# A change to a kernel

A Trainium2 kernel in Tile for eight cores. Each change is traced through the code before it is run; then its result is given, and at the end why.

## The inputs

From the reference program:

~~~python
D_MODEL = 2048
BATCH = 1
SEQ = 512
DEPTH = 1
N_META = 16
D_MIX = D_MODEL
ATTN_WIDTH = D_MIX // 2
MLSTM_WIDTH = D_MIX - ATTN_WIDTH
ATTN_HEAD_DIM = 64
ATTN_HEADS = ATTN_WIDTH // (2 * ATTN_HEAD_DIM)
ATTN_V_DIM = 2 * ATTN_HEAD_DIM
ROPE_THETA = 10000.0
Q_BLOCK = 128
PAD_LEN = Q_BLOCK - N_META
MLSTM_HEADS = 4
MLSTM_V_DIM = MLSTM_WIDTH // MLSTM_HEADS
MLSTM_QK_DIM = MLSTM_V_DIM // 2
MLSTM_CHUNK = 64
CONV_WIDTH = 4
FORGET_BIAS_INIT = 3.0
PEER_HEADS = 8
PEER_N_KEYS = 128
PEER_N_EXPERTS = PEER_N_KEYS * PEER_N_KEYS
PEER_SUB_DIM = 128
PEER_KEY_DIM = 2 * PEER_SUB_DIM
PEER_TOPK = 16
PEER_TOK_BLOCK = 128
EPS = 1e-6
NEG = -1e30
IN_SIZES = (
    ATTN_HEADS * 2 * ATTN_HEAD_DIM,
    ATTN_HEADS * 2 * ATTN_HEAD_DIM,
    ATTN_HEADS * ATTN_V_DIM,
    MLSTM_HEADS * MLSTM_QK_DIM,
    MLSTM_HEADS * MLSTM_QK_DIM,
    MLSTM_HEADS * MLSTM_V_DIM,
    MLSTM_HEADS * MLSTM_V_DIM,
    MLSTM_HEADS,
    MLSTM_HEADS,
)
IN_COLS = sum(IN_SIZES)
def setup_float32(seed: int = 0) -> dict:
    key = jax.random.key(0)
    ks = jax.random.split(key, 18)
    f32 = jnp.float32
    nrm = lambda k, shape, scale: scale * jax.random.normal(k, shape, f32)
    return {
        'x': nrm(ks[0], (BATCH, SEQ, D_MODEL), 1.0),
        'meta_tokens': nrm(ks[1], (N_META, D_MODEL), 1.0),
        'norm_mix_w': 1.0 + nrm(ks[2], (DEPTH, D_MODEL), 0.02),
        'w_in': nrm(ks[3], (DEPTH, D_MODEL, IN_COLS), D_MODEL ** -0.5),
        'attn_lambda_qk': nrm(ks[4], (DEPTH, 4, ATTN_HEAD_DIM), 0.1),
        'attn_subln_w': 1.0 + nrm(ks[5], (DEPTH, ATTN_V_DIM), 0.02),
        'mlstm_conv_w': nrm(ks[6], (DEPTH, CONV_WIDTH, 2 * MLSTM_HEADS * MLSTM_QK_DIM), CONV_WIDTH ** -0.5),
        'mlstm_conv_b': nrm(ks[7], (DEPTH, 2 * MLSTM_HEADS * MLSTM_QK_DIM), 0.02),
        'mlstm_i_b': nrm(ks[8], (DEPTH, MLSTM_HEADS), 0.1),
        'mlstm_f_b': FORGET_BIAS_INIT + nrm(ks[9], (DEPTH, MLSTM_HEADS), 0.5),
        'mlstm_norm_w': 1.0 + nrm(ks[10], (DEPTH, MLSTM_WIDTH), 0.02),
        'w_out': nrm(ks[11], (DEPTH, D_MIX, D_MODEL), D_MIX ** -0.5),
        'norm_ffn_w': 1.0 + nrm(ks[12], (DEPTH, D_MODEL), 0.02),
        'peer_w_q': nrm(ks[13], (DEPTH, D_MODEL, PEER_HEADS * PEER_KEY_DIM), D_MODEL ** -0.5),
        'peer_sub_keys': nrm(ks[14], (DEPTH, PEER_HEADS, 2, PEER_N_KEYS, PEER_SUB_DIM), PEER_SUB_DIM ** -0.5),
        'peer_u': nrm(ks[15], (DEPTH, PEER_N_EXPERTS, D_MODEL), D_MODEL ** -0.5),
        'peer_v': nrm(ks[16], (DEPTH, PEER_N_EXPERTS, D_MODEL), D_MODEL ** -0.5),
        'norm_final_w': 1.0 + nrm(ks[17], (D_MODEL,), 0.02),
    }
def setup_float32(seed=0):
    import zlib
    import numpy as np
    out = dict(_drawn_inputs(seed))
    spreads = {}
    factors = {'norm_mix_w': 2.743,
     'attn_lambda_qk': 8.0,
     'attn_subln_w': 5.126,
     'mlstm_conv_b': 8.0,
     'mlstm_i_b': 64.0,
     'mlstm_norm_w': 8.0,
     'norm_ffn_w': 8.0,
     'peer_w_q': 6.42,
     'peer_sub_keys': 6.43,
     'peer_u': 7.066,
     'peer_v': 6.408,
     'norm_final_w': 8.004}
    for name, (base, spread) in spreads.items():
        noise = np.random.default_rng([zlib.crc32(name.encode()), seed]).standard_normal(out[name].shape)
        drawn = base * np.exp(spread * noise) if base else spread * noise
        out[name] = __import__('jax').numpy.asarray(drawn.astype(out[name].dtype))
    for name, factor in factors.items():
        out[name] = (out[name] * factor).astype(out[name].dtype)
    return out
def setup_inputs():
    return {k: jnp.asarray(v).astype(jnp.bfloat16) for k, v in setup_float32(0).items()}
~~~

## The kernel

This version passes the check below. Parts that the changes do not touch are left out, as marked.

~~~python
import math
import ml_dtypes
import numpy as np
import concourse.bass as bass
import concourse.tile as tile
from concourse import mybir
from concourse.kernels.custom_comms.mesh import (
    tile_mesh_allgather_device,
    tile_mesh_alltoall_device,
    tile_mesh_reducescatter_device,
)
F = mybir.dt.float32
B = mybir.dt.bfloat16
H = mybir.dt.float16
# ... lines 15 to 17 left out
AX = mybir.AxisListType
RG = [list(range(8))]
# ... lines 20 to 43 left out
    two = np.concatenate([np.eye(64), np.eye(64)], 0).astype(np.float32)
    blk = (p[:, None] // 8 == p[None, :] // 8).astype(np.float32)
    cm = np.where(p[None, :] > p[:, None], -1e30, 0.0).astype(np.float32)
# ... lines 47 to 53 left out
def kernel(tc, ins, outs, dbg=None):
    nc = tc.nc
    te, ve, se, ge, sy = nc.tensor, nc.vector, nc.scalar, nc.gpsimd, nc.sync
# ... lines 57 to 60 left out
    z1d = nc.dram_tensor("z1d", [8, 528], F)
    pid = nc.partition_id()
    hd = pid // 2
    AO, BO, CO = 0, 65536, 131072
# ... lines 65 to 67 left out
        tc.tile_pool(name="ps", bufs=1, space=bass.MemoryType.PSUM) as psp,
    ):
# ... lines 70 to 73 left out
        def ps(kind, dt=F):
            n = 512 if dt == F else 1024
            cnt[0] += 1
            return psp.tile([128, n], dt, name=f"ps{cnt[0]}", tag=kind, bufs=NB[kind])
        alt = [0]
        def acc():
            alt[0] += 1
            return ps("z" if alt[0] % 2 else "at")
# ... lines 82 to 88 left out
        def rsqrt(dst, src, scale):
            se.activation(dst, src, AF.Sqrt, bias=epsT[0:dst.shape[0]], scale=scale)
            ve.reciprocal(dst, dst)
# ... lines 92 to 95 left out
        identF = bump("identF", [128, 128], F)
        identB = bump("identB", [128, 128], B)
        identH = bump("identH", [128, 128], H)
        blk = bump("blk", [128, 128], F)
        onesF = bump("onesF", [128, 128], F)
        onesB = bump("onesB", [128, 128], B)
        vT = bump("vT", [128, 48], F)
        cmB = bump("cmB", [128, 128], B)
        lut = bump("lut", [128, 256], F)
        epsT = bump("epsT", [128, 1], F)
# ... lines 106 to 110 left out
        winQ = sb("winQ", [128, 16, 256], B, AO)
        X = sb("X", [128, 2, 16, 528], H, AO + 8448)
        xlo, xhi = X[:, 0], X[:, 1]
        winM = sb("winM", [128, 16, 128], B, AO + 42240)
        winG = sb("winG", [128, 16, 8], B, AO + 46336)
        ZA = sb("ZA", [8, 528], F, AO + 46592)
        Zg = sb("Zg", [8, 64], F, AO + 48704)
        winN = sb("winN", [128, 16, 384], B, AO + 50240)
        diag = sb("diag", [128, 4, 128], H, AO + 62528)
        mAll = sb("mAll", [128, 8, 528], H, AO)
        lamt = sb("lamt", [128, 256], B, AO + 64576)
# ... lines 122 to 125 left out
        ftmp = sb("ftmp", [128, 128], F, BO + 21248)
        xmt = sb("xmt", [128, 16, 16], F, BO + 21760)
        cur[0] = C2
        rsbc = bump("rsbc", [128, 528], F)
        rcos = bump("rcos", [128, 528], F)
        rsin = bump("rsin", [128, 528], F)
        zr = [bump(f"zr{i}", [128, 528], F) for i in range(2)]
        zt = [bump(f"zt{i}", [128, 528], F) for i in range(2)]
        cmT = bump("cmT", [128, 128], F)
        mpre = bump("mpre", [128, 532], H)
        qr = bump("qr", [128, 528], F)
        kr = bump("kr", [128, 528], F)
        rowS = bump("rowS", [1, 528], F)
        rowM = sb("rowM", [1, 528], F, C2 + 4224)
        rowI = bump("rowI", [1, 528], F)
        R = sb("R", [33, 528], F, C2 + 2112)
        onesN = bump("onesN", [1, 128], F)
        dg = [sb(f"dg{i}", [128, 5, 128], B, BO + 22784 + 1280 * i) for i in range(2)]
        rsl = bump("rsl", [128, 2, 8], F)
        rsh = bump("rsh", [128, 8], B)
        prq = bump("prq", [128, 2, 4], F)
        vmhi = bump("vmhi", [128, 5, 258], H)
        vmlo = bump("vmlo", [128, 5, 256], H)
        osig = bump("osig", [128, 4, 128], F)
        subw = bump("subw", [128, 128], F)
        subB = bump("subB", [128, 128], B)
        mnw = bump("mnw", [128, 128], B)
        m16 = bump("m16", [128, 528], H)
        Pt = [bump(f"P{i}", [128, 2, 528], H) for i in range(2)]
        At = [bump(f"A{i}", [128, 528], H) for i in range(4)]
        ATt = [bump(f"AT{i}", [128, 5, 128], H) for i in range(2)]
        Wt = [bump(f"W{i}", [128, 512], F) for i in range(2)]
        dgm = bump("dgm", [128, 4, 128], F)
        SW = bump("SW", [128, 5, 512], H)
        mix = bump("mix", [128, 4, 260], F)
        junk = bump("junk", [128, 512], B)
        gb = bump("gb", [1, 4], F)
        gbB = bump("gbB", [1, 4], B)
        ssqp = bump("ssqp", [128, 5, 4], F)
        rs5 = tiny("rs5", 8)
        nrs = tiny("nrs", 8)
        ccol = tiny("ccol", 8)
        emt = tiny("emt", 4)
        lam = tiny("lam", 4)
        ssa = tiny("ssa", 4)
        mxs = [[tiny(f"mx{t}{c}", 4) for c in range(2)] for t in range(4)]
        Zs = [tiny(f"Z{t}", 8) for t in range(4)]
        rzs = [tiny(f"rz{t}", 2) for t in range(4)]
        dens = [tiny(f"den{t}", 1) for t in range(4)]
# ... lines 175 to 210 left out
        pv = ps("tp", B)
# ... lines 212 to 220 left out
        ge.memset(vmhi[:, 4], 0.0)
        ge.memset(vmlo[:, 4], 0.0)
        ge.memset(vmhi[:, :, 256:258], 1.0)
        ge.memset(SW[:, 4], 0.0)
        for i in range(2):
            ge.memset(ATt[i][:, 4], 0.0)
        ge.memset(mpre[:, 0:3], 0.0)
        ge.memset(mix[:, :, 257:260], 0.0)
        def xtrans(k):
            p, kk = divmod(k, 4)
            px = ps("tp", B)
            for t in range(4):
                te.transpose(px[:, t * 128:t * 128 + 128], xnp[p][:, t, kk * 128:(kk + 1) * 128], identB[:])
            se.activation(xhi[:, k, 16:528], px[:, 0:512], AF.Copy, scale=vT[:, k:k + 1])
            ve.scalar_tensor_tensor(xlo[:, k, 16:528], px[:, 0:512], vT[:, k:k + 1], xhi[:, k, 16:528], ALU.mult, ALU.subtract)
            t = kk
            se.activation(junk[:], xnp[p][:, t], AF.Square, accum_out=ssqp[:, t, p:p + 1])
        def metatrans():
            pxm = ps("tp", B)
            for k in range(16):
                te.transpose(pxm[:, k * 16:k * 16 + 16], xm[:, k * 128:(k + 1) * 128], identB[0:16, 0:16])
            ve.tensor_tensor(xmt[:], pxm[:, 0:256].rearrange("p (k t) -> p k t", k=16), vT[:, 0:16, None].to_broadcast([128, 16, 16]), ALU.mult)
            ve.tensor_copy(xhi[:, :, 0:16], xmt[:])
            ve.tensor_tensor(xlo[:, :, 0:16], xmt[:], xhi[:, :, 0:16], ALU.subtract)
            for p in range(4):
                xp = xm[:, p * 512:(p + 1) * 512]
                ve.scalar_tensor_tensor(junk[0:16], xp, 1.0, xp, ALU.mult, ALU.mult, accum_out=ssqp[0:16, 4, p:p + 1])
            pv = ps("tp", B)
            te.transpose(pv[:, 0:21], vec[0:21, :], identB[0:21, 0:21])
            ve.tensor_copy(vT[:, 16:37], pv[:, 0:21])
        zq, zk = ps("z"), ps("z")
        xtrans(0)
        for k in range(17):
            if k < 15:
                xtrans(k + 1)
            if k == 13:
                metatrans()
            for off, z in ((0, zq), (128, zk)):
                if k < 16:
# ... lines 260 to 482 stand in the diff
                 AO, AO + 4096, AO + 8192, AO + 12288, CO]
        u3 = ins["peer_u"][0].rearrange("(e p) d -> e p d", p=128)
        uss = {}
        def uload(e):
# ... lines 487 to 492 stand in the diff
            us = uss.pop(e)
            for hf in range(2):
                rot[0] += 1
                pu = ps(("z", "at")[rot[0] % 2], B)
                for k in range(8):
                    kk = hf * 8 + k
                    te.transpose(pu[:, k * 128:(k + 1) * 128], us[:, kk * 128:(kk + 1) * 128], identB[:])
                dst = uT[e][:, hf * 8:hf * 8 + 8]
                src = pu[:].rearrange("p (k e) -> p k e", k=8)
                if engs[hf] == "a":
                    se.copy(dst, src)
                else:
                    ve.tensor_copy(dst, src)
            if e in after:
# ... lines 507 to 581 stand in the diff
        x1T = sb("x1T", [128, 16, 64], F, C2 + 16512)
        t1 = sb("t1", [128, 16, 64], F, C2 + 20608)
        lob = [sb(f"lob{i}", [128, 4, 64], F, C2 + 24704 + 1024 * i) for i in range(2)]
        sq = sb("sq", [128, 16, 64], B, C2 + 26752)
        own = sb("own", [128, 16, 64], H, C2 + 28800)
        x1h = sb("x1h", [128, 16, 64], H, C2 + 30848)
        wq = sb("wq", [128, 16, 256], B, C2 + 32896)
        h2 = [sb(f"h2{i}", [128, 8, 8, 64], H, C2 + 41088 + 8192 * i) for i in range(2)]
        x1n = sb("x1n", [64, 2048], H, C2 + 57472)
        keyT = sb("keyT", [128, 2, 128], F, C2 + 61568)
        keyN = sb("keyN", [128, 2, 128], B, C2 + 62592)
        rsm = sb("rsm", [64, 4], F, C2 + 64128)
# ... lines 594 to 600 stand in the diff
        tile_mesh_alltoall_device(tc, mixr[:], mix[:], "R (S j) a f -> S (a j) R f", replica_groups=RG)
        hold = sy.dma_start(scr[:], mixr[0:1, 7, 0:16])
        behind[0] = hold.ins
# ... lines 604 to 609 stand in the diff
                sy.dma_start(wq[:], ins["peer_w_q"][0].rearrange("(k p) c -> p k c", p=128))
            ve.tensor_tensor(rsm[:], mixr[:, 0::2, 256], mixr[:, 1::2, 256], ALU.add)
            rsqrt(rsm[:], rsm[:], 1.0 / 256)
            for h in range(4):
                blk_ = mixr[:, 2 * h:2 * h + 2, 128:256]
                if h % 2:
                    se.activation(blk_, blk_, AF.Copy, scale=rsm[:, h:h + 1])
                else:
                    ve.tensor_scalar(blk_, blk_, rsm[:, h:h + 1], None, ALU.mult)
            def mixtrans(hf):
                pm_ = ps("at")
                for r in range(8):
                    te.transpose(pm_[:, r * 64:(r + 1) * 64], mixr[:, r, hf * 128:(hf + 1) * 128], identF[0:64, 0:64])
                src = pm_[:].rearrange("p (k t) -> p k t", k=8)
                hi = mixT[:, hf * 8:hf * 8 + 8, 0:64]
# ... lines 625 to 639 stand in the diff
                        for k in range(k0, k0 + 8):
# ... lines 641 to 656 stand in the diff
            ve.reciprocal(pss[:, 64:128], rsv[:])
            for i in range(2):
                hs = slice(i * 8, i * 8 + 8)
                ve.tensor_tensor(own[:, hs], t1[:, hs], pss[:, None, 64:128].to_broadcast([128, 8, 64]), ALU.mult)
            with tc.collective(replica_groups=RG, shared_outs=[h2[0][:], h2[1][:]], sems=2) as cc:
                for i in range(2):
                    cc.remote_dma_broadcast_einops(h2[i][:], own[:, i * 8:i * 8 + 8], remote_sem=cc.sems[i], repeat="R p k t -> S p R k t")
                for i in range(2):
                    cc.wait_inc(cc.sems[i], 16, acquire=[h2[i][:]])
            for e in range(8, 12):
                utrans(e, "av")
            for hf in range(2):
                pr = ps("tp", H)
                for k in range(8):
                    te.transpose(pr[0:64, k * 128:(k + 1) * 128], x1h[:, hf * 8 + k], identH[:])
                se.copy(x1n[:, hf * 1024:(hf + 1) * 1024], pr[0:64, :])
            pk = ps("tp", B)
            for s in range(2):
                te.transpose(pk[:, s * 128:(s + 1) * 128], keyN[:, s], identB[:])
            ve.tensor_copy(keyT[:], pk[:, 0:256].rearrange("p (s n) -> p s n", s=2))
            for e in range(12, 16):
                utrans(e, "av")
        S0 = C2 + 36992
        S1 = C2 + 60544
        qT = sb("qT", [128, 2, 512], F, C2)
        ssb = sb("ssb", [128, 4, 2, 128], F, C2 + 4096)
        Aact = sb("Aact", [128, 16, 512], B, C2 + 8320)
        OH1 = [sb(f"OH1{i}", [128, 128, 16], H, C2 + 24704 + 4096 * i) for i in range(2)]
        iotC = sb("iotC", [128, 128, 16], H, CO)
        OH2 = [sb(f"OH2{i}", [128, 128, 16], H, CO + 4096 + 4096 * i) for i in range(2)]
        cand = sb("cand", [128, 2, 256], F, S0)
        lk = sb("lk", [128, 2, 16, 16], F, S0 + 2048)
        rta = [sb(f"rta{i}", [128, 3, 2, 16], H, C2 + 57472 + 1536 * i) for i in range(2)]
# ... lines 690 to 707 left out
        hold = sy.dma_start(scr2[:], h2[1][0:1, 7, 7, 0:16])
# ... lines 709 to 727 left out
            pz = ps("tp")
# ... lines 729 to 770 left out
                pp = ps("tp")
# ... lines 772 to 784 left out
                pg = ps("tp")
# ... lines 786 to 817 left out
        fin = [sb(f"fin{t}", [128, 8, 256], B, AO + 4096 * t) for t in range(4)]
# ... lines 819 to 841 left out
        def final_b(t):
            s1, s2 = s12[t][:, 0:1], s12[t][:, 1:2]
            pf2 = ps("tp")
# ... lines 845 to 850 left out
            else:
                parts = [fin[t][:, 2 * h:2 * h + 2] for h in range(4)]
                with tc.collective(replica_groups=RG, shared_outs=parts, sems=4) as cc:
# ... lines 854 to 859 left out
        with tc.manual_schedule(engines={mybir.EngineType.PE, mybir.EngineType.Activation, mybir.EngineType.DVE}):
# ... lines 861 to 881 left out
~~~

## The check

Each version is built for the chip and then run in the instruction-level simulator with its race detector on. The run must end, and the outputs must be finite and agree with the reference within bounds. A version can fail by a data race, a semaphore race, a deadlock, NaN or inf, wrong values, a read of memory that it has not written, or a refusal by the build. The simulator fills memory that was never written with NaN and refuses most reads of bytes that still belong to an earlier tile. Tile gives a tile its slot at its first write; tiles of one tag take their slots in the order in which the code first writes them, while other ready work may be reordered; a deadlock over slots is found when the kernel is built.

## Change 1, to the kernel above

~~~diff
--- before.py
+++ after.py
@@ -260,223 +260,17 @@
                     te.matmul(z[:], winQ[:, k, off:off + 128], xhi[:, k, 16:528], start=k == 0, stop=False)
                 if k > 0:
                     te.matmul(z[:], winQ[:, k - 1, off:off + 128], xlo[:, k - 1, 16:528], start=False, stop=k == 16)
+        for j in range(4):
+            ve.tensor_scalar(diag[:, j], identF[:], vT[:, 32 + j:33 + j], None, ALU.mult)
+        ve.tensor_copy(gb[:, 0:1], gbB[:, 0:1])
+        ve.tensor_scalar(gb[:, 1:2], gbB[:, 1:2], -1.0, None, ALU.mult)
+        ve.tensor_scalar(nrs[:, 5:6], vT[:, 36:37], 0.5, None, ALU.mult)
+        ve.tensor_copy(cmB[:], ftmp[:])
         ve.tensor_reduce(rs5[:, 0:5], ssqp[:], AX.X, ALU.add)
         rsqrt(rs5[:, 0:5], rs5[:, 0:5], 1.0 / 2048)
-        se.copy(zr[0][:, 16:528], zq[:])
-        ve.tensor_copy(zr[1][:, 16:528], zk[:])
-        ve.tensor_copy(rsh[:, 0:5], rs5[:, 0:5])
-        ve.tensor_copy(rsl[:, 0, 0:5], rsh[:, 0:5])
-        ve.tensor_tensor(rsl[:, 1, 0:5], rs5[:, 0:5], rsl[:, 0, 0:5], ALU.subtract)
-        for i in range(2):
-            for t in range(5):
-                ve.tensor_scalar(dg[i][:, t], identB[:], rsl[:, i, t:t + 1], None, ALU.mult)
-        for i, sc in enumerate((0.125, -0.125)):
-            ve.tensor_scalar(prq[:, i], rs5[:, 0:4], sc, None, ALU.mult)
-        def rotate(i, n0):
-            for b in range(4):
-                sy.dma_start(zt[i][b * 32:b * 32 + 32, n0:528], zr[i][(b ^ 1) * 32:(b ^ 1) * 32 + 32, n0:528])
-        rotate(0, 16)
-        def gatecols():
-            pgx, km = ps("tp"), ps("at")
-            mine = bass.ds(pid * 64 + 16, 64)
-            for k in range(16):
-                te.matmul(pgx[0:8, 0:128], winG[:, k], X[:, :, k, mine], start=k == 0, stop=False)
-            for k in range(16):
-                te.matmul(pgx[0:8, 128:160], winG[:, k], X[:, :, k, 0:16], start=False, stop=k == 15)
-            for k in range(16):
-                te.matmul(km[:, 0:32], winQ[:, k, 128:256], X[:, :, k, 0:16], start=k == 0, stop=k == 15)
-            se.copy(Zg[:], pgx[0:8, 64:128])
-            ve.tensor_tensor(Zg[:], pgx[0:8, 0:64], Zg[:], ALU.add)
-            tile_mesh_allgather_device(tc, ZA[:, 16:528].rearrange("p (r t) -> p r t", r=8), Zg[:], "R p t -> S p R t", replica_groups=RG)
-            se.copy(ZA[:, 0:16], pgx[0:8, 144:160])
-            ve.tensor_tensor(ZA[:, 0:16], pgx[0:8, 128:144], ZA[:, 0:16], ALU.add)
-            se.copy(zr[1][:, 0:16], km[:, 16:32])
-            ve.tensor_tensor(zr[1][:, 0:16], km[:, 0:16], zr[1][:, 0:16], ALU.add)
-            rotate(1, 0)
-        def rsbcast():
-            pb, pb2 = ps("tp"), ps("tp")
-            for i in range(2):
-                te.matmul(pb[:], onesB[:], dg[i][:, 0:4].rearrange("p t n -> p (t n)"), start=i == 0, stop=i == 1)
-            for i in range(2):
-                te.matmul(pb2[:, 0:16], onesB[:], dg[i][:, 4, 0:16], start=i == 0, stop=i == 1)
-            se.copy(rsbc[:, 16:528], pb[:])
-            se.copy(rsbc[:, 0:16], pb2[:, 0:16])
-        def rope():
-            for i, dst in enumerate((qr, kr)):
-                n0 = 0 if i else 16
-                ge.tensor_tensor(zr[i][:, n0:], zr[i][:, n0:], rcos[:, n0:], ALU.mult)
-                ve.tensor_tensor(zt[i][:, n0:], zt[i][:, n0:], rsin[:, n0:], ALU.mult)
-                if i:
-                    ve.tensor_tensor(zt[i][:], zt[i][:], zr[i][:], ALU.add)
-                    ve.tensor_tensor(dst[:], zt[i][:], rsbc[:], ALU.mult)
-                else:
-                    ve.tensor_tensor(dst[:, n0:], zt[i][:, n0:], zr[i][:, n0:], ALU.add)
-        ve.tensor_copy(cmB[:], ftmp[:])
-        ve.tensor_copy(gb[:, 0:1], gbB[:, 0:1])
-        ve.tensor_scalar(gb[:, 1:2], gbB[:, 1:2], -1.0, None, ALU.mult)
-        rowC = R[0:1, :]
-        def gaterows():
-            ge.memset(R[:], 0.0)
-            sy.dma_start(z1d[:], ZA[:])
-            hold = sy.dma_start(rowS[:], z1d[bass.ds(4 + hd, 1), :])
-            sy.dma_start(rowI[:], z1d[bass.ds(hd, 1), :])
-            ve.tensor_tensor(rowS[:], rowS[:], rsbc[0:1, :], ALU.mult)
-            se.activation(rowS[:], rowS[:], AF.Softplus, scale=-1.0, bias=gb[:, 1:2])
-            ge.tensor_tensor(rowI[:], rowI[:], rsbc[0:1, :], ALU.mult)
-            ve.tensor_tensor_scan(rowM[:], onesF[0:1, 0:1].to_broadcast([1, 528]), rowS[:], 0.0, ALU.mult, ALU.add)
-            ve.scalar_tensor_tensor(rowC, rowI[:], gb[:, 0:1], rowM[:], ALU.add, ALU.add)
-            ve.tensor_tensor_scan(rowI[:], rowC, rowC, -3.0e38, ALU.max, ALU.max)
-            ve.tensor_tensor(R[32:33, :], rowM[:], rowI[:], ALU.subtract)
-            return hold
-        neglam = lam[:, 3:4]
-        def scores(t):
-            nx = (t + 1) * 128
-            P, Z = Pt[t % 2], Zs[t]
-            segs = [(0, 16 + nx)] if t < 3 else [(0, 400), (400, 528)]
-            banks = {}
-            def raw(c):
-                cs = slice(c * 64, c * 64 + 64)
-                for si in reversed(range(len(segs))):
-                    lo, hi = segs[si]
-                    banks[c, si] = ps("at")
-                    te.matmul(banks[c, si][:, 0:hi - lo], qr[cs, 16 + t * 128:144 + t * 128], kr[cs, lo:hi], start=True, stop=si != len(segs) - 1)
-            def soft(c):
-                mx = mxs[t][c]
-                last = len(segs) - 1
-                n = segs[last][1] - segs[last][0]
-                te.matmul(banks[c, last][:, n - 128:n], identB[:], cmB[:], start=False, stop=True)
-                for si, (lo, hi) in enumerate(segs):
-                    ve.tensor_reduce(mx[:, si:si + 1], banks[c, si][:, 0:hi - lo], AX.X, ALU.max)
-                if last:
-                    ve.tensor_tensor(mx[:, 0:1], mx[:, 0:1], mx[:, 1:2], ALU.max)
-                ve.tensor_tensor(mx[:, 2:3], mx[:, 0:1], prq[:, 1, t:t + 1], ALU.mult)
-                for si, (lo, hi) in enumerate(segs):
-                    se.activation(P[:, c, lo:hi], banks[c, si][:, 0:hi - lo], AF.Exp, bias=mx[:, 2:3], scale=prq[:, 0, t:t + 1],
-                                  accum_out=Z[:, 2 * c + si:2 * c + si + 1])
-                if last:
-                    ve.tensor_tensor(Z[:, 2 * c:2 * c + 1], Z[:, 2 * c:2 * c + 1], Z[:, 2 * c + 1:2 * c + 2], ALU.add)
-            def fin():
-                rz, A_ = rzs[t], At[t]
-                ve.reciprocal(rz[:], Z[:, 0:4:2])
-                ve.tensor_tensor(rz[:, 1:2], rz[:, 1:2], neglam, ALU.mult)
-                n = 144 + t * 128
-                ve.tensor_scalar(P[:, 1, 0:n], P[:, 1, 0:n], rz[:, 1:2], None, ALU.mult)
-                ve.scalar_tensor_tensor(A_[:, 0:n], P[:, 0, 0:n], rz[:, 0:1], P[:, 1, 0:n], ALU.mult, ALU.add)
-            return raw, soft, fin
-        po = []
-        def atrans(t):
-            A_, AT = At[t], ATt[t % 2]
-            pt = ps("tp", H)
-            te.transpose(pt[:, 512:640], A_[:, 0:128], identH[:])
-            for j in range(t + 1):
-                te.transpose(pt[:, j * 128:(j + 1) * 128], A_[:, 16 + j * 128:144 + j * 128], identH[:])
-            se.copy(AT[0:16, 4], pt[0:16, 512:640])
-            se.copy(AT[:, 0:t + 1], pt[:, 0:t * 128 + 128].rearrange("p (j q) -> p j q", q=128))
-        def pvmm(t):
-            if not po:
-                po.append(ps("z"))
-            ts_ = slice(t * 128, (t + 1) * 128)
-            AT = ATt[t % 2]
-            for n_, j in enumerate([4] + list(range(t + 1))):
-                te.matmul(po[0][:, ts_], AT[:, j], vmhi[:, j, 0:128], start=n_ == 0, stop=False)
-                te.matmul(po[0][:, ts_], AT[:, j], vmlo[:, j, 0:128], start=False, stop=n_ == t + 1)
-            se.activation(junk[:, 0:128], po[0][:, ts_], AF.Square, accum_out=ssa[:, t:t + 1])
-        mp = []
-        def mproj(lo, hi):
-            if not mp:
-                mp.extend((ps("z"), ps("at")))
-            a, b = mp
-            for k in range(lo, hi):
-                te.matmul(a[:], winM[:, k], xhi[:, k, 16:528], start=k == 0, stop=k == 15)
-            if hi == 16:
-                for k in range(16):
-                    te.matmul(b[:, 0:16], winM[:, k], xhi[:, k, 0:16], start=k == 0, stop=k == 15)
-                ve.tensor_tensor(mpre[:, 19:531], a[:], rsbc[:, 16:528], ALU.mult)
-                ve.tensor_tensor(mpre[:, 3:19], b[:, 0:16], rsbc[:, 0:16], ALU.mult)
-        def conv():
-            th, y = zr[0], zt[0]
-            a, b = ps("z"), ps("tp")
-            for j in range(4):
-                te.matmul(a[:], diag[:, j], mpre[:, 16 + j:528 + j], start=j == 0, stop=j == 3)
-            for j in range(4):
-                te.matmul(b[:, 0:16], diag[:, j], mpre[:, j:16 + j], start=j == 0, stop=j == 3)
-            for o, src in ((slice(0, 16), b[:, 0:16]), (slice(16, 528), a[:])):
-                se.activation(th[:, o], src, AF.Tanh, scale=0.5, bias=nrs[:, 5:6])
-                ve.tensor_scalar(y[:, o], src, vT[:, 36:37], None, ALU.add)
-            ve.scalar_tensor_tensor(m16[:], th[:], 1.0, y[:], ALU.add, ALU.mult)
-            tile_mesh_allgather_device(tc, mAll[:], m16[:], "R p n -> S p R n", replica_groups=RG)
-        mob = []
-        def nmo(t):
-            if not mob:
-                mob.append(ps("z"))
-            a = mob[0][:, t * 128:(t + 1) * 128]
-            for k in range(16):
-                te.matmul(a, xhi[:, k, 16 + t * 128:144 + t * 128], winN[:, k, 256:384], start=t == 0 and k == 0, stop=t == 3 and k == 15)
-            if t == 3:
-                for u in range(4):
-                    b = mob[0][:, u * 128:(u + 1) * 128]
-                    se.activation(osig[:, u], b, AF.Tanh, scale=nrs[:, u:u + 1])
-                    ve.scalar_tensor_tensor(osig[:, u], osig[:, u], 1.0, mnw[:], ALU.add, ALU.mult)
-        def nv(t):
-            a = ps("z")
-            w = slice(0, 128) if t == 4 else slice(16 + t * 128, 144 + t * 128)
-            for k in range(16):
-                te.matmul(a[:, 0:256], xhi[:, k, w], winN[:, k, 0:256], start=k == 0, stop=k == 15)
-            n = 16 if t == 4 else 128
-            rr = rs5[0:n, t:t + 1]
-            se.activation(vmhi[0:n, t, 0:256], a[0:n, 0:256], AF.Copy, scale=rr)
-            ve.scalar_tensor_tensor(vmlo[0:n, t], a[0:n, 0:256], rr, vmhi[0:n, t, 0:256], ALU.mult, ALU.subtract)
-        def swtile(st):
-            ns, c0 = (16, 0) if st == 4 else (128, st * 128)
-            N = 512 - c0
-            W = Wt[st % 2]
-            bias = ccol[0:ns, st:st + 1]
-            if st == 4:
-                se.activation(W[0:16, :], rsbc[0:16, 16:528], AF.Exp, bias=bias)
-            else:
-                se.activation(W[:, 0:128], dgm[:, st], AF.Exp, bias=bias)
-                if N > 128:
-                    se.activation(W[:, 128:N], rsbc[:, c0 + 144:528], AF.Exp, bias=bias)
-            pq = ps("at")
-            kcol = slice(0, 128) if st == 4 else slice(16 + c0, 144 + c0)
-            te.matmul(pq[:, 0:N], mAll[:, bass.ds(2 * hd + 1, 1), kcol].rearrange("p o n -> p (o n)"),
-                      mAll[:, bass.ds(2 * hd, 1), 16 + c0:528].rearrange("p o n -> p (o n)"), start=True, stop=True)
-            ve.scalar_tensor_tensor(SW[0:ns, st, c0:512], pq[0:ns, 0:N], 0.25 * 128.0 ** -0.5, W[0:ns, 0:N], ALU.mult, ALU.mult)
-        def numer(t):
-            pn = ps("at")
-            ts_ = slice(t * 128, (t + 1) * 128)
-            for n_, s in enumerate([4] + list(range(t + 1))):
-                te.matmul(pn[:, 0:129], SW[:, s, ts_], vmhi[:, s, 128:257], start=n_ == 0, stop=False)
-                te.matmul(pn[:, 0:128], SW[:, s, ts_], vmlo[:, s, 128:256], start=False, stop=n_ == t + 1)
-            den = dens[t]
-            ve.tensor_scalar(den[:], pn[:, 128:129], -1.0, emt[:, t:t + 1], ALU.mult, ALU.max)
-            ve.tensor_tensor(den[:], den[:], pn[:, 128:129], ALU.max)
-            ve.reciprocal(den[:], den[:])
-            se.activation(junk[:, 128:256], pn[:, 0:128], AF.Square, scale=den[:], accum_out=mix[:, t, 256:257])
-            ve.scalar_tensor_tensor(mix[:, t, 128:256], pn[:, 0:128], den[:], osig[:, t], ALU.mult, ALU.mult)
-        for j in range(4):
-            ve.tensor_scalar(diag[:, j], identF[:], vT[:, 32 + j:33 + j], None, ALU.mult)
-        ve.tensor_scalar(nrs[:, 0:4], rs5[:, 0:4], 0.5, None, ALU.mult)
-        ve.tensor_scalar(mnw[:], mnw[:], 0.5, None, ALU.mult)
-        ve.tensor_scalar(nrs[:, 5:6], vT[:, 36:37], 0.5, None, ALU.mult)
-        ve.tensor_scalar(subw[:], subB[:], 0.8, None, ALU.mult)
-        l4 = lamt[:].rearrange("p (a b d) -> p a b d", a=2, b=2)
-        lprod = ftmp[:].rearrange("p (a d) -> p a d", a=2)
-        ve.tensor_tensor(lprod, l4[:, :, 0], l4[:, :, 1], ALU.mult)
-        ve.tensor_reduce(lam[:, 0:2], lprod, AX.X, ALU.add)
-        se.activation(lam[:, 0:2], lam[:, 0:2], AF.Exp)
-        ve.tensor_tensor(lam[:, 2:3], lam[:, 1:2], lam[:, 0:1], ALU.subtract)
-        ve.tensor_scalar(neglam, lam[:, 2:3], -0.2, None, ALU.add)
         wout = [sb(f"wout{k}", [128, 2048], B, BO + 4096 * k) for k in range(16)]
         wo = ins["w_out"][0].rearrange("(k p) c -> k p c", p=128)
         scrB = tiny("scrB", 16, H)
-        def wrest():
-            hold = sy.dma_start(scrB[0:1, :], mAll[0:1, 7, 512:528])
-            with tc.issue_after(hold.ins):
-                for k in list(range(11, 16)) + list(range(7)):
-                    sy.dma_start(wout[k][:], wo[k])
-                for e in range(8):
-                    uload(e)
         uslot = [4, 5, 6, 7, 8, 9, 12, 13, 10, 11, 14, 15, 0, 1, 2, 3]
         uT = [sb(f"uT{e}", [128, 16, 128], B, AO + 4096 * uslot[e]) for e in range(16)]
         stage = [CO, CO + 4096, CO + 8192, AO + 42240, AO, AO + 4096, AO + 8192, AO + 12288, CO, CO + 4096, CO + 8192,
@@ -487,6 +281,9 @@
             us = sb(f"us{e}", [128, 2048], B, stage[e])
             sy.dma_start(us[:], u3[e])
             uss[e] = us
+        def wload(ks):
+            for k in ks:
+                sy.dma_start(wout[k][:], wo[k])
         rot, behind = [0], [None]
         after = {0: [8], 1: [9], 2: [10], 4: [11], 5: [12], 6: [13], 7: [14], 8: [15]}
         def utrans(e, engs):
@@ -507,75 +304,293 @@
                 with tc.issue_after(behind[0]):
                     for n_ in after[e]:
                         uload(n_)
-        with tc.manual_schedule(engines={mybir.EngineType.PE}):
-            gatecols()
-            mproj(0, 8)
-            rsbcast()
-            rope()
-            mproj(8, 16)
-            hold = gaterows()
+        neglam = lam[:, 3:4]
+        rowC = R[0:1, :]
+        segs3 = ((0, 400), (400, 528))
+        banks, mob, po, pns, pqs_, nvs = {}, [], [], {}, {}, {}
+        def rotate(i, n0):
+            for b in range(4):
+                eng = (se if b % 2 else sy) if i == 0 else sy
+                eng.dma_start(zt[i][b * 32:b * 32 + 32, n0:528], zr[i][(b ^ 1) * 32:(b ^ 1) * 32 + 32, n0:528])
+        def raw(t):
+            q = lambda c: qr[c * 64:c * 64 + 64, 16 + t * 128:144 + t * 128]
+            k = lambda c, lo, hi: kr[c * 64:c * 64 + 64, lo:hi]
+            if t < 3:
+                for c in range(2):
+                    banks[t, c] = ps("at")
+                    te.matmul(banks[t, c][:, 0:144 + t * 128], q(c), k(c, 0, 144 + t * 128), start=True, stop=False)
+                return
+            banks[3, 2] = ps("at")
+            for c in range(2):
+                banks[3, c] = ps("at")
+                o = slice(c * 128, c * 128 + 128)
+                te.matmul(banks[3, 2][:, o], q(c), k(c, 400, 528), start=True, stop=False)
+                te.matmul(banks[3, c][:, 0:400], q(c), k(c, 0, 400), start=True, stop=True)
+                te.matmul(banks[3, 2][:, o], identB[:], cmB[:], start=False, stop=True)
+        def cm(t):
+            n = 144 + t * 128
+            for c in range(2):
+                te.matmul(banks[t, c][:, n - 128:n], identB[:], cmB[:], start=False, stop=True)
+        def pieces(t, c):
+            if t < 3:
+                return [(0, 144 + t * 128, banks[t, c][:, 0:144 + t * 128])]
+            return [(0, 400, banks[3, c][:, 0:400]), (400, 528, banks[3, 2][:, c * 128:c * 128 + 128])]
+        def rowmax(t):
+            for c in range(2):
+                mx = mxs[t][c]
+                for si, (lo, hi, src) in enumerate(pieces(t, c)):
+                    ve.tensor_reduce(mx[:, si:si + 1], src, AX.X, ALU.max)
+            for c in range(2):
+                mx = mxs[t][c]
+                if t == 3:
+                    ve.tensor_tensor(mx[:, 0:1], mx[:, 0:1], mx[:, 1:2], ALU.max)
+                ve.tensor_tensor(mx[:, 2:3], mx[:, 0:1], prq[:, 1, t:t + 1], ALU.mult)
+        def exps(t):
+            for c in range(2):
+                for si, (lo, hi, src) in enumerate(pieces(t, c)):
+                    se.activation(Pt[t % 2][:, c, lo:hi], src, AF.Exp, bias=mxs[t][c][:, 2:3], scale=prq[:, 0, t:t + 1],
+                                  accum_out=Zs[t][:, 2 * c + si:2 * c + si + 1])
+        def attn(t):
+            P, Z, rz = Pt[t % 2], Zs[t], rzs[t]
+            if t == 3:
+                ve.tensor_tensor(Z[:, 0:4:2], Z[:, 0:4:2], Z[:, 1:4:2], ALU.add)
+            ve.reciprocal(rz[:], Z[:, 0:4:2])
+            ve.tensor_tensor(rz[:, 1:2], rz[:, 1:2], neglam, ALU.mult)
+            n = 144 + t * 128
+            ve.tensor_scalar(P[:, 1, 0:n], P[:, 1, 0:n], rz[:, 1:2], None, ALU.mult)
+            ve.scalar_tensor_tensor(At[t][:, 0:n], P[:, 0, 0:n], rz[:, 0:1], P[:, 1, 0:n], ALU.mult, ALU.add)
+        def atrans(t):
+            A_, AT = At[t], ATt[t % 2]
+            pt = ps("tp", H)
+            te.transpose(pt[:, 512:640], A_[:, 0:128], identH[:])
+            for j in range(t + 1):
+                te.transpose(pt[:, j * 128:(j + 1) * 128], A_[:, 16 + j * 128:144 + j * 128], identH[:])
+            se.copy(AT[0:16, 4], pt[0:16, 512:640])
+            se.copy(AT[:, 0:t + 1], pt[:, 0:t * 128 + 128].rearrange("p (j q) -> p j q", q=128))
+        def pvmm(t):
+            if not po:
+                po.append(ps("z"))
+            ts_ = slice(t * 128, (t + 1) * 128)
+            AT = ATt[t % 2]
+            for n_, j in enumerate([4] + list(range(t + 1))):
+                te.matmul(po[0][:, ts_], AT[:, j], vmhi[:, j, 0:128], start=n_ == 0, stop=False)
+                te.matmul(po[0][:, ts_], AT[:, j], vmlo[:, j, 0:128], start=False, stop=n_ == t + 1)
+            se.activation(junk[:, 0:128], po[0][:, ts_], AF.Square, accum_out=ssa[:, t:t + 1])
+        def nmo(t):
+            if not mob:
+                mob.append(ps("z"))
+            a = mob[0][:, t * 128:(t + 1) * 128]
+            for k in range(16):
+                te.matmul(a, xhi[:, k, 16 + t * 128:144 + t * 128], winN[:, k, 256:384], start=t == 0 and k == 0, stop=t == 3 and k == 15)
+        def nv(t):
+            nvs[t] = a = ps("z")
+            w = slice(0, 128) if t == 4 else slice(16 + t * 128, 144 + t * 128)
+            for k in range(16):
+                te.matmul(a[:, 0:256], xhi[:, k, w], winN[:, k, 0:256], start=k == 0, stop=k == 15)
+        def nvout(t):
+            n, a = 16 if t == 4 else 128, nvs[t]
+            rr = rs5[0:n, t:t + 1]
+            se.activation(vmhi[0:n, t, 0:256], a[0:n, 0:256], AF.Copy, scale=rr)
+            ve.scalar_tensor_tensor(vmlo[0:n, t], a[0:n, 0:256], rr, vmhi[0:n, t, 0:256], ALU.mult, ALU.subtract)
+        def swdims(st):
+            return (16, 0) if st == 4 else (128, st * 128)
+        def wexp(st):
+            ns, c0 = swdims(st)
+            N, W, bias = 512 - c0, Wt[(st + 1) % 2 if st < 4 else 0], ccol[0:ns, st:st + 1]
+            if st == 4:
+                se.activation(W[0:16, :], rsbc[0:16, 16:528], AF.Exp, bias=bias)
+            else:
+                se.activation(W[:, 0:128], dgm[:, st], AF.Exp, bias=bias)
+                if N > 128:
+                    se.activation(W[:, 128:N], rsbc[:, c0 + 144:528], AF.Exp, bias=bias)
+        def swtile(st):
+            ns, c0 = swdims(st)
+            N, W = 512 - c0, Wt[(st + 1) % 2 if st < 4 else 0]
+            pq = ps("tp")
+            kcol = slice(0, 128) if st == 4 else slice(16 + c0, 144 + c0)
+            te.matmul(pq[:, 0:N], mAll[:, bass.ds(2 * hd + 1, 1), kcol].rearrange("p o n -> p (o n)"),
+                      mAll[:, bass.ds(2 * hd, 1), 16 + c0:528].rearrange("p o n -> p (o n)"), start=True, stop=True)
+            ve.scalar_tensor_tensor(SW[0:ns, st, c0:512], pq[0:ns, 0:N], 0.25 * 128.0 ** -0.5, W[0:ns, 0:N], ALU.mult, ALU.mult)
+        def numer(t):
+            pns[t] = pn = ps("at")
+            ts_ = slice(t * 128, (t + 1) * 128)
+            for n_, s in enumerate([4] + list(range(t + 1))):
+                te.matmul(pn[:, 0:129], SW[:, s, ts_], vmhi[:, s, 128:257], start=n_ == 0, stop=False)
+                te.matmul(pn[:, 0:128], SW[:, s, ts_], vmlo[:, s, 128:256], start=False, stop=n_ == t + 1)
+        def mixout(t):
+            pn, den = pns[t], dens[t]
+            ve.tensor_scalar(den[:], pn[:, 128:129], -1.0, emt[:, t:t + 1], ALU.mult, ALU.max)
+            ve.tensor_tensor(den[:], den[:], pn[:, 128:129], ALU.max)
+            ve.reciprocal(den[:], den[:])
+            se.activation(junk[:, 128:256], pn[:, 0:128], AF.Square, scale=den[:], accum_out=mix[:, t, 256:257])
+            ve.scalar_tensor_tensor(mix[:, t, 128:256], pn[:, 0:128], den[:], osig[:, t], ALU.mult, ALU.mult)
+        with tc.manual_schedule(engines={mybir.EngineType.PE, mybir.EngineType.Activation, mybir.EngineType.DVE}):
+            pgx, km, pb, pb2 = ps("tp"), ps("at"), ps("tp"), ps("at")
+            mpa, mpb = ps("z"), ps("at")
+            mine = bass.ds(pid * 64 + 16, 64)
+            for k in range(16):
+                te.matmul(km[:, 0:32], winQ[:, k, 128:256], X[:, :, k, 0:16], start=k == 0, stop=k == 15)
+            for k in range(16):
+                te.matmul(pgx[0:8, 0:128], winG[:, k], X[:, :, k, mine], start=k == 0, stop=False)
+            for k in range(16):
+                te.matmul(pgx[0:8, 128:160], winG[:, k], X[:, :, k, 0:16], start=False, stop=k == 15)
+            se.copy(zr[0][:, 16:528], zq[:])
+            rotate(0, 16)
+            ve.tensor_copy(zr[1][:, 16:528], zk[:])
+            ve.tensor_reduce(zr[1][:, 0:16], km[:, 0:32].rearrange("p (i t) -> p t i", i=2), AX.X, ALU.add)
+            rotate(1, 0)
+            ve.tensor_reduce(Zg[:], pgx[0:8, 0:128].rearrange("p (i t) -> p t i", i=2), AX.X, ALU.add)
+            ve.tensor_copy(rsh[:, 0:5], rs5[:, 0:5])
+            ve.tensor_copy(rsl[:, 0, 0:5], rsh[:, 0:5])
+            ve.tensor_tensor(rsl[:, 1, 0:5], rs5[:, 0:5], rsl[:, 0, 0:5], ALU.subtract)
+            for t in range(5):
+                ve.tensor_scalar(dg[0][:, t], identB[:], rsl[:, 0, t:t + 1], None, ALU.mult)
+            ge.tensor_tensor(dg[1][:], identB[:, None, :].to_broadcast([128, 5, 128]), rsl[:, 1, 0:5, None].to_broadcast([128, 5, 128]), ALU.mult)
+            tile_mesh_allgather_device(tc, ZA[:, 16:528].rearrange("p (r t) -> p r t", r=8), Zg[:], "R p t -> S p R t", replica_groups=RG)
+            ve.tensor_reduce(ZA[:, 0:16], pgx[0:8, 128:160].rearrange("p (i t) -> p t i", i=2), AX.X, ALU.add)
+            for i, sc in enumerate((0.125, -0.125)):
+                ve.tensor_scalar(prq[:, i], rs5[:, 0:4], sc, None, ALU.mult)
+            ve.tensor_scalar(nrs[:, 0:4], rs5[:, 0:4], 0.5, None, ALU.mult)
+            for k in range(8):
+                te.matmul(mpa[:], winM[:, k], xhi[:, k, 16:528], start=k == 0, stop=False)
+            for i in range(2):
+                te.matmul(pb[:], onesB[:], dg[i][:, 0:4].rearrange("p t n -> p (t n)"), start=i == 0, stop=i == 1)
+            for i in range(2):
+                te.matmul(pb2[:, 0:16], onesB[:], dg[i][:, 4, 0:16], start=i == 0, stop=i == 1)
+            se.copy(rsbc[:, 16:528], pb[:])
+            se.copy(rsbc[:, 0:16], pb2[:, 0:16])
+            se.activation(lam[:, 3:4], epsT[:], AF.Softplus)
+            sy.dma_start(z1d[:], ZA[:])
+            hold = sy.dma_start(rowS[:], z1d[bass.ds(4 + hd, 1), :])
+            sy.dma_start(rowI[:], z1d[bass.ds(hd, 1), :])
+            for k in range(8, 16):
+                te.matmul(mpa[:], winM[:, k], xhi[:, k, 16:528], start=False, stop=k == 15)
+            for k in range(16):
+                te.matmul(mpb[:, 0:16], winM[:, k], xhi[:, k, 0:16], start=k == 0, stop=k == 15)
+            for i, n0 in ((0, 16), (1, 0)):
+                ge.tensor_tensor(zr[i][:, n0:], zr[i][:, n0:], rcos[:, n0:], ALU.mult)
+                ve.tensor_tensor(zt[i][:, n0:], zt[i][:, n0:], rsin[:, n0:], ALU.mult)
+                ve.tensor_tensor((zt[1] if i else qr)[:, n0:], zt[i][:, n0:], zr[i][:, n0:], ALU.add)
+            ve.tensor_tensor(kr[:], zt[1][:], rsbc[:], ALU.mult)
+            ge.memset(R[:], 0.0)
+            ve.tensor_tensor(mpre[:, 19:531], mpa[:], rsbc[:, 16:528], ALU.mult)
+            ve.tensor_tensor(mpre[:, 3:19], mpb[:, 0:16], rsbc[:, 0:16], ALU.mult)
+            ve.tensor_tensor(rowS[:], rowS[:], rsbc[0:1, :], ALU.mult)
+            se.activation(rowS[:], rowS[:], AF.Softplus, scale=-1.0, bias=gb[:, 1:2])
+            ge.tensor_tensor(rowI[:], rowI[:], rsbc[0:1, :], ALU.mult)
             with tc.issue_after(hold.ins):
-                for k in range(7, 11):
-                    sy.dma_start(wout[k][:], wo[k])
-            def both(t):
-                raw, soft, fin = scores(t)
-                raw(0)
-                raw(1)
-                nmo(t)
-                soft(0)
-                soft(1)
-                fin()
+                for e in range(3):
+                    uload(e)
             nv(4)
-            conv()
-            wrest()
-            both(0)
+            l4 = lamt[:].rearrange("p (a b d) -> p a b d", a=2, b=2)
+            lprod = ftmp[:].rearrange("p (a d) -> p a d", a=2)
+            ve.tensor_tensor(lprod, l4[:, :, 0], l4[:, :, 1], ALU.mult)
+            ve.tensor_reduce(lam[:, 0:2], lprod, AX.X, ALU.add)
+            se.activation(lam[:, 0:2], lam[:, 0:2], AF.Exp)
+            ve.tensor_tensor(lam[:, 2:3], lam[:, 1:2], lam[:, 0:1], ALU.subtract)
+            ve.tensor_scalar(neglam, lam[:, 2:3], -0.2, None, ALU.add)
+            nvout(4)
+            ca, cb = ps("z"), ps("tp")
+            for j in range(4):
+                te.matmul(ca[:], diag[:, j], mpre[:, 16 + j:528 + j], start=j == 0, stop=j == 3)
+            for j in range(4):
+                te.matmul(cb[:, 0:16], diag[:, j], mpre[:, j:16 + j], start=j == 0, stop=j == 3)
+            th, y = zr[0], zt[0]
+            ve.tensor_tensor_scan(rowM[:], onesF[0:1, 0:1].to_broadcast([1, 528]), rowS[:], 0.0, ALU.mult, ALU.add)
+            for o, src in ((slice(16, 528), ca[:]), (slice(0, 16), cb[:, 0:16])):
+                se.activation(th[:, o], src, AF.Tanh, scale=0.5, bias=nrs[:, 5:6])
+                ve.tensor_scalar(y[:, o], src, vT[:, 36:37], None, ALU.add)
+            ve.scalar_tensor_tensor(m16[:], th[:], 1.0, y[:], ALU.add, ALU.mult)
+            tile_mesh_allgather_device(tc, mAll[:], m16[:], "R p n -> S p R n", replica_groups=RG)
+            hold = sy.dma_start(scrB[0:1, :], mAll[0:1, 7, 512:528])
+            with tc.issue_after(hold.ins):
+                uload(3)
+                wload(range(8))
+                for e in range(4, 8):
+                    uload(e)
+            raw(0)
+            nmo(0)
+            cm(0)
+            nmo(1)
             nv(0)
-            both(1)
+            ve.scalar_tensor_tensor(rowC, rowI[:], gb[:, 0:1], rowM[:], ALU.add, ALU.add)
+            rowmax(0)
+            exps(0)
+            ve.tensor_tensor_scan(rowI[:], rowC, rowC, -3.0e38, ALU.max, ALU.max)
+            nvout(0)
+            attn(0)
+            raw(1)
+            nmo(2)
+            cm(1)
+            nmo(3)
+            atrans(0)
+            rowmax(1)
+            exps(1)
+            ve.tensor_tensor(R[32:33, :], rowM[:], rowI[:], ALU.subtract)
+            ve.tensor_scalar(mnw[:], mnw[:], 0.5, None, ALU.mult)
+            for u in range(4):
+                se.activation(osig[:, u], mob[0][:, u * 128:(u + 1) * 128], AF.Tanh, scale=nrs[:, u:u + 1])
+            attn(1)
+            for u in range(4):
+                ve.scalar_tensor_tensor(osig[:, u], osig[:, u], 1.0, mnw[:], ALU.add, ALU.mult)
             nv(1)
-            both(2)
-            nmo(3)
-            pc = ps("tp")
+            nvout(1)
+            raw(2)
+            pc, Mb = ps("tp"), ps("z")
+            te.matmul(Mb[:], onesN[0:1, :], rowI[:, 16:528], start=True, stop=True)
             p3 = pc[:, 0:165].rearrange("p (t c) -> p t c", t=5)
             for t in range(5):
                 sl = slice(0, 128) if t == 4 else slice(16 + t * 128, 144 + t * 128)
                 te.matmul(p3[:, t], R[:, sl], identF[0:33, 0:33], start=t == 0, stop=t == 4)
-            Mb = ps("z")
-            te.matmul(Mb[:], onesN[0:1, :], rowI[:, 16:528], start=True, stop=True)
+            cm(2)
+            pvmm(0)
+            ve.tensor_tensor(dgm[:], Mb[:].rearrange("p (j t) -> p j t", j=4), cmT[:, None, :].to_broadcast([128, 4, 128]), ALU.add)
+            se.copy(rsbc[:, 16:528], Mb[:])
             ve.tensor_copy(ccol[:, 0:4], p3[:, 0:4, 0])
             ve.tensor_copy(ccol[0:16, 4:5], p3[0:16, 4, 0:1])
             ve.tensor_scalar(emt[:], p3[:, 0:4, 32], 85.0, None, ALU.min)
-            ve.tensor_tensor(dgm[:], Mb[:].rearrange("p (j t) -> p j t", j=4), cmT[:, None, :].to_broadcast([128, 4, 128]), ALU.add)
-            se.copy(rsbc[:, 16:528], Mb[:])
-            raw, soft, fin = scores(3)
-            raw(0)
+            rowmax(2)
+            exps(2)
             nv(2)
-            soft(0)
+            wexp(4)
+            wexp(0)
+            attn(2)
+            atrans(1)
             swtile(4)
             swtile(0)
-            raw(1)
+            nvout(2)
+            raw(3)
+            pvmm(1)
+            rowmax(3)
+            exps(3)
             nv(3)
-            soft(1)
-            fin()
-            se.activation(emt[:], emt[:], AF.Exp)
+            wexp(1)
+            wexp(2)
+            atrans(2)
+            nvout(3)
+            attn(3)
             swtile(1)
             swtile(2)
+            wexp(3)
+            se.activation(emt[:], emt[:], AF.Exp)
+            numer(0)
+            pvmm(2)
+            mixout(0)
+            numer(1)
             swtile(3)
-            se.activation(lam[:, 0:1], SW[:, 3, 511:512], AF.Sqrt)
-            atrans(0)
-            atrans(1)
-            pvmm(0)
-            numer(0)
-            pvmm(1)
-            numer(1)
-            atrans(2)
-            pvmm(2)
+            mixout(1)
             atrans(3)
             numer(2)
+            mixout(2)
             pvmm(3)
             numer(3)
-        rsqrt(ssa[:], ssa[:], 1.0 / 128)
-        for t in range(4):
-            ve.scalar_tensor_tensor(mix[:, t, 0:128], po[0][:, t * 128:(t + 1) * 128], ssa[:, t:t + 1], subw[:], ALU.mult, ALU.mult)
+            ve.tensor_scalar(subw[:], subB[:], 0.8, None, ALU.mult)
+            se.activation(ssa[:], ssa[:], AF.Sqrt, bias=epsT[:], scale=1.0 / 128)
+            ve.reciprocal(ssa[:], ssa[:])
+            for t in range(4):
+                if t == 2:
+                    mixout(3)
+                ve.scalar_tensor_tensor(mix[:, t, 0:128], po[0][:, t * 128:(t + 1) * 128], ssa[:, t:t + 1], subw[:], ALU.mult, ALU.mult)
         mixr = sb("mixr", [64, 8, 260], F, C2 + 4096)
         mixT = sb("mixT", [128, 16, 128], H, C2 + 12416)
         xpad = sb("xpad", [128, 2048], B, C2)
@@ -594,7 +609,7 @@
         scr = sb("scr", [1, 16], F, C2 + 64416)
         scr2 = sb("scr2", [1, 16], H, C2 + 64480)
         rsv = sb("rsv", [128, 64], F, C2 + 64160)
-        ve.memset(xpad[64:128], 0.0)
+        ge.memset(xpad[64:128], 0.0)
         xr = x2.rearrange("(a r j) d -> r a j d", r=8, j=16)
         for aa in range(4):
             sy.dma_start(xpad[aa * 16:(aa + 1) * 16], xr[bass.ds(pid, 1), aa].rearrange("r j d -> (r j) d"))
@@ -604,6 +619,8 @@
         with tc.issue_after(hold.ins):
             sy.dma_start(keyN[:], ins["peer_sub_keys"][0, 0].rearrange("s n d -> n s d"))
         with tc.manual_schedule(engines={mybir.EngineType.PE}):
+            with tc.issue_after(hold.ins):
+                wload(range(8, 16))
             for e in range(6):
                 utrans(e, "av")
             with tc.issue_after(hold.ins):
@@ -625,15 +642,15 @@
                 se.copy(hi, src)
                 ve.tensor_tensor(mixT[:, hf * 8:hf * 8 + 8, 64:128], src, hi, ALU.subtract)
             pss = ps("tp")
-            for g in range(4):
-                pw = acc()
-                gs = slice(g * 4, g * 4 + 4)
-                for k0 in (0, 8):
-                    if g == 0 and k0 == 0:
-                        mixtrans(0)
-                        utrans(6, "av")
-                        mixtrans(1)
-                        utrans(7, "av")
+            mixtrans(0)
+            utrans(6, "av")
+            mixtrans(1)
+            utrans(7, "av")
+            pws = [acc() for g in range(4)]
+            for k0 in (0, 8):
+                for g in range(4):
+                    pw = pws[g]
+                    gs = slice(g * 4, g * 4 + 4)
                     for c4 in range(4):
                         c = g * 4 + c4
                         o = slice(c4 * 128, c4 * 128 + 128)
@@ -641,16 +658,18 @@
                             te.matmul(pw[:, o], wout[k][:, c * 128:(c + 1) * 128], mixT[:, k], start=k == 0 and c4 == 0, stop=False)
                         if k0:
                             te.matmul(pw[:, c4 * 128:c4 * 128 + 64], xpad[:, c * 128:(c + 1) * 128], identB[:, 0:64], start=False, stop=c4 == 3)
-                if g:
-                    for c4 in range(4):
-                        c = g * 4 - 4 + c4
-                        te.matmul(pss[:, 0:64], onesB[:], sq[:, c], start=c == 0, stop=False)
-                pv4 = pw[:].rearrange("p (c h t) -> p c h t", c=4, h=2)
-                se.copy(lob[g % 2][:], pv4[:, :, 1])
-                ve.tensor_tensor(x1T[:, gs], pv4[:, :, 0], lob[g % 2][:], ALU.add)
-                se.activation(sq[:, gs], x1T[:, gs], AF.Square)
-                ve.tensor_tensor(t1[:, gs], x1T[:, gs], vT[:, 16 + g * 4:20 + g * 4, None].to_broadcast([128, 4, 64]), ALU.mult)
-                se.copy(x1h[:, gs], x1T[:, gs])
+                    if not k0:
+                        continue
+                    if g:
+                        for c4 in range(4):
+                            c = g * 4 - 4 + c4
+                            te.matmul(pss[:, 0:64], onesB[:], sq[:, c], start=c == 0, stop=False)
+                    pv4 = pw[:].rearrange("p (c h t) -> p c h t", c=4, h=2)
+                    se.copy(lob[g % 2][:], pv4[:, :, 1])
+                    ve.tensor_tensor(x1T[:, gs], pv4[:, :, 0], lob[g % 2][:], ALU.add)
+                    se.activation(sq[:, gs], x1T[:, gs], AF.Square)
+                    ve.tensor_tensor(t1[:, gs], x1T[:, gs], vT[:, 16 + g * 4:20 + g * 4, None].to_broadcast([128, 4, 64]), ALU.mult)
+                    se.copy(x1h[:, gs], x1T[:, gs])
             for c in range(12, 16):
                 te.matmul(pss[:, 0:64], onesB[:], sq[:, c], start=False, stop=c == 15)
             se.activation(rsv[:], pss[:, 0:64], AF.Sqrt, bias=epsT[:], scale=1.0 / 2048)
~~~

### Trace

1. Hunks in order.
   - (a) `diag`, `gb`, `nrs[:,5:6]` and `cmB` move up. The old helpers (`gatecols`, `rope`, `scores`, `conv` and the rest) go.
   - (b) `wload` is added and `wrest` removed.
   - (c) The attention/mLSTM phase becomes one block ordered by hand on PE, ACT and DVE. `pb2` moves from tag "tp" to "at", `swtile`'s `pq` from "at" to "tp", and `raw(3)` shares one tail bank. `dg[1]` is built on `ge`, half of `rotate(0)` issues from `se`, and `wout`/`us` loads are re-timed.
   - (d) The `xpad` memset moves to `ge`.
   - (e) `wload(range(8, 16))` follows the all-to-all.
   - (f) The w_out product holds four accumulators, with k0 as the outer loop.

2. Hunk (a): is everything written before these reads? `vT[:, 32 + j]` and `vT[:, 36:37]` come from `ve.tensor_copy(vT[:, 16:37], pv[:, 0:21])` in `metatrans`, called at k == 13, before this point. `cmB` reads `ftmp` before `lprod` overwrites it, since `lprod` now stands in the block. The loads of `gbB` and `ftmp` are left out, but both names were read at a similar place before. Closed by those lines.

3. Early reductions. `pgx[0:8, 0:128].rearrange("p (i t) -> p t i", i=2)` reduced over X gives [8,64], hi plus lo, the size of `Zg`. Columns 128:160 give [8,16] for `ZA[:, 0:16]`, and `km[:, 0:32]` gives [128,16]. These equal the old copy-and-add pairs. Each has one PSUM input and an fp32 SBUF output on VectorE, which is legal.

4. `dg[1]` on GpSimd: both inputs are in SBUF, `identB` as [128,5,128] and `rsl[:, 1, 0:5, None]` broadcast to the same shape. No PSUM is touched. `rsl[:, 1]` is written by the DVE subtract above it. Legal.

5. Tag "z", supposing only two slots, as `zq` and `zk` living together require.
   - `mpa` takes zq's slot after `se.copy(zr[0]...)`; `nv(4)` takes zk's after the DVE copy.
   - `ca` follows mpa's `mpre` read. `mob` follows `nvout(4)`, which on ACT and DVE stands before the conv reads. `nv(0)` follows the `th`/`y` reads.
   - `nv(1)` follows `nvout(0)`. `Mb` follows the `osig` tanh, `po` follows `nvout(1)`.
   - `nv(2)` follows the `dgm` and `rsbc` reads of Mb; `nv(3)` follows `nvout(2)`. `po` stays to the end.
   Each release is printed earlier than the PE instruction that needs it, and depends only on earlier PE work. No cycle.

6. Tag "tp" with two slots: `pgx`, `pb`, `cb`, `atrans(0)`, `pc`, `atrans(1)`, pq for 4 and 0, `atrans(2)`, pq for 1 and 2, pq for 3, `atrans(3)`. pq 4 is freed by a DVE multiply that needs `wexp(4)`, printed before `swtile(4)`. `swtile(1)` needs `wexp(1)`, which rewrites `Wt[0]` after stt 4. In DVE order stt 4 and stt 0 precede `rowmax(3)`, so ACT can pass exps(3) and reach `wexp(1)`. `wexp(3)` rewrites `Wt[0]` after `swtile(1)`, as printed. Consistent.

7. Tag "at": `km`, `pb2`, `mpb`, two for each of raw 0 to 2, three for raw(3), then the numers. Does raw(3) ask for more than exists? It needs three live banks at once; `NB` is left out, so the count cannot be confirmed. With three or more slots, raw(3)'s allocations wait at most on `exps(2)`, which precedes it on ACT. With only two the build would find a cycle, but no printed line says two.

8. The shared tail bank in raw(3). c=0 uses partitions 0–63, c=1 uses 64–127, and both write `banks[3, 2]`. The Trainium skill, on PSUM, says writes from different row tiles into one bank must not overlap. PE order is: c0 tail, c0 main in another bank, `identB`/`cmB` with all 128 rows into c0's columns, then c1 tail. The full-height matmul shares array rows with both, and matmuls start and complete in program order on that engine. The two half-height writes are therefore never neighbours; the line `te.matmul(banks[3, 2][:, o], identB[:], cmB[:], start=False, stop=True)` separates them.
   Bits: c1's `start=True` clears the bank's written bits, but c0's group is already finished and its data remains. The values stand.

9. Softmax at t = 3: pieces are (0,400) and (400,528). `Z` columns 0,1 and 2,3 are filled by `exps`, and `Z[:, 0:4:2] + Z[:, 1:4:2]` joins them. At t = 0 only columns 0 and 2 are written, and `Z[:, 0:4:2]` reads just those. `Pt[0]` is rewritten by exps(2) after attn(0) has read it. `At[0]` has 144 columns written; its transposes read 0:128 and 16:144.

10. AT buffers: `atrans(2)` rewrites `ATt[0]` after `pvmm(0)`; `atrans(3)` rewrites `ATt[1]` after `pvmm(1)`; `pvmm(2)` and `pvmm(3)` follow their own copies. `numer(1)` stands before `swtile(3)` but reads SW rows 4, 0, 1 only. `numer(2)` needs rows up to 2, already written. `numer(3)` follows `swtile(3)`. V rows: nvout 4, 0, 1, 2, 3 each precede their reader.

11. Rows: `ge.memset(R[:], 0.0)` lies on rcos bytes (C2+2112) and comes after the rope reads. `rowM` lies on rsin and is first written by the scan, later still. `rowC` needs the memset, `rowI` and `rowM`, all printed before. `R[32:33]` precedes the `pc` matmuls. `rsbc` is overwritten by Mb after `kr`, `mpre`, `rowS` and `rowI` have used it.

12. Loads: do us4..us7 at AO destroy `mAll` (AO..AO+8448) before `swtile` reads it? `uload(4)` is printed first, but a new tile gets its bytes only once the earlier owner's accessors are done, and the sync queue is not ordered by hand, so the load waits for swtile(3). us3 lies on `winM`, last read by mpb. wout 5 and 6 lie on `ftmp`, `xmt` and `dg`, whose last uses stand earlier. `wload` covers 0..7 and then 8..15, each once.

13. `xpad`: the `ge` memset fills rows 64–127 and the DMAs fill 0–63; bf16 SBUF on GpSimd is fine.

14. Four accumulators: `pws` alternate z and at, two each, all live through k0 = 0. `mixtrans` and `utrans(6)`, `utrans(7)` precede their first writes, and no later z/at tile is asked for before they drain. Per bank, start occurs only at c4=0, k=0. c4=1..3 find clear bits at k=0 and overwrite; k0=8 adds onto set bits; the xpad product adds last, with stop at c4=3. After `pv4` is read the bank is free. The `pss` sums keep their order: c 0..11 inside the loop, 12..15 after.

15. Weighing: no printed line breaks an order or a shape. The riskiest access is the second write of the shared tail bank, closed by the full-height mask matmul between the halves. The remaining doubt is the unseen "at" count with three banks live. The forecast is a pass.

Verdict before the run: it passes the check (chance of passing: 77 in 100).

### Result

The version failed with a data race.

~~~text
concourse.bass_interp.WorkerRaceCondition: Worker process crashed during simulation: 3 (exit code 1), 4 (exit code 1), 5 (exit code 1), 6 (exit code 1), 7 (exit code 1), 8 (exit code 1)
Worker 3 raised bass_rust.PsumBankConflict: PSUM bank conflict (core 2): PE WRITE(ps191_966) and the earlier PE WRITE(ps191_966) both use PSUM bank 5, partitions 0-31, and nothing orders them: the earlier instruction is PE instruction #779 and engine PE is only synchronized with PE instructions through #774. PSUM collision: two Tensor Engine matmuls from different row tiles (stationary operands at SBUF partitions 0 and 64, tiling mode 64x128) write the same PSUM bank quadrant (partitions 0-127 and 0-127) without ordering. The PE array runs different row tiles of one tiling mode concurrently; o [cut]
Prior Instruction I-968 :  PE Matmult out=[dt.float32@ps191_966_set:[[512, 128], [1, 128]]] in=[dt.float32@kr_148_set+400:[[528, 64], [1, 128]], dt.float32@qr_147_set+400:[[528, 64], [1, 128]]] start_tensor_calc=True stop_tensor_calc=False tile_size=(64, 128) tile_position=(0, 0)  layer=timed_kernel
Current Instruction I-972 :  PE Matmult out=[dt.float32@ps191_966_set+128:[[512, 128], [1, 128]]] in=[dt.float32@kr_148_set+34192:[[528, 64], [1, 128]], dt.float32@qr_147_set+34192:[[528, 64], [1, 128]]] start_tensor_calc=True stop_tensor_calc=False tile_size=(64, 128) tile_position=(64, 0)  layer=timed_kernel
Prior Instruction Traceback:
File "kernel.py", line 562, in kernel
raw(3)
File "kernel.py", line 327, in raw
te.matmul(banks[3, 2][:, o], q(c), k(c, 400, 528), start=True, stop=False)
~~~

## Why change 1 failed

Another version passed the same check. Against the failing version:

~~~diff
--- before.py
+++ after.py
@@ -320,13 +320,13 @@
                     banks[t, c] = ps("at")
                     te.matmul(banks[t, c][:, 0:144 + t * 128], q(c), k(c, 0, 144 + t * 128), start=True, stop=False)
                 return
-            banks[3, 2] = ps("at")
             for c in range(2):
-                banks[3, c] = ps("at")
-                o = slice(c * 128, c * 128 + 128)
-                te.matmul(banks[3, 2][:, o], q(c), k(c, 400, 528), start=True, stop=False)
+                banks[3, c], banks[3, 2 + c] = ps("at"), ps("z" if c else "at")
+                te.matmul(banks[3, 2 + c][:, 0:128], q(c), k(c, 400, 528), start=True, stop=False)
+            for c in range(2):
                 te.matmul(banks[3, c][:, 0:400], q(c), k(c, 0, 400), start=True, stop=True)
-                te.matmul(banks[3, 2][:, o], identB[:], cmB[:], start=False, stop=True)
+            for c in range(2):
+                te.matmul(banks[3, 2 + c][:, 0:128], identB[:], cmB[:], start=False, stop=True)
         def cm(t):
             n = 144 + t * 128
             for c in range(2):
@@ -334,7 +334,7 @@
         def pieces(t, c):
             if t < 3:
                 return [(0, 144 + t * 128, banks[t, c][:, 0:144 + t * 128])]
-            return [(0, 400, banks[3, c][:, 0:400]), (400, 528, banks[3, 2][:, c * 128:c * 128 + 128])]
+            return [(0, 400, banks[3, c][:, 0:400]), (400, 528, banks[3, 2 + c][:, 0:128])]
         def rowmax(t):
             for c in range(2):
                 mx = mxs[t][c]
~~~

In `raw(3)` both heads' tails go into one bank: `te.matmul(banks[3, 2][:, o], q(c), k(c, 400, 528), start=True, stop=False)`. For c=0 the operands lie on partitions 0–63, row tile (0, 0); for c=1 on 64–127, row tile (64, 0), columns 128–255 of the same bank. PE order is I-968 (c=0 tail), c=0's 400-column matmul, the full-height `identB` matmul into c=0's columns, then I-972 (the c=1 tail). No semaphore makes PE wait for I-968: it is PE instruction #779, and PE is synchronized only through #774. The message calls this a collision: two row tiles of one tiling mode, which the PE array runs concurrently, write one bank quadrant without ordering. Tile gives two PE instructions queue order only.

The repair gives each head its own tail tile, `banks[3, 2 + c]`, c=1's under tag "z", so no two row tiles of one tiling mode share a bank. That cures it.

The PSUM page agrees that different row tiles may not use one bank at once and that software must synchronize them, with error 1004 measured when they collide. Whether the full-height matmul between the two happens to keep them apart on silicon was not run. The TensorE page says matmuls start and complete in program order, but that order still lets different row tiles overlap, so the chip's outcome is unsettled.

The trace in hindsight. Step 8 found the exact pair and closed it wrongly. It rested on "matmuls start and complete in program order" and on the `identB` matmul that "separates them". Program order is not separation: the same TensorE page has matmuls of different row tiles overlapping with starts about 4 ns apart. That the full-height matmul ends the overlap was assumed, and the checker counts only synchronization. The printed `q(c)` and `k(c, lo, hi)` slices with one `banks[3, 2]` showed two row tiles of one tiling mode in one bank, and Tile's queue order is not enough between them: each needs its own PSUM tile, or a wait or an explicit drain between them. The removed `raw` took a fresh `ps("at")` per head and segment, which protected it.

Step 6 wrote that stt 4 and stt 0 stand before `rowmax(3)`, which the code bears out. Step 7's three live "at" banks are right for the failing code; the passing version also takes three "at" and one "z". Step 15 repeated the false closure of step 8, so its "no printed line breaks an order or a shape" is false too, and it left the remaining doubt on the "at" count instead. The trace named no second fault.

To carry over. When an edit packs outputs of matmuls of one tiling mode whose operands start at different partitions (0 and 64) into one PSUM bank quadrant, require a separate PSUM tile per row tile, or a wait or an explicit drain between them; PE queue order, even with a full-height matmul between, does not count.
